# A change to a kernel

A Trainium2 kernel in Tile for eight cores. Each change is traced through the code before it is run; then its result is given, and at the end why.

## The inputs

From the reference program:

~~~python
D_MODEL = 1024
BATCH = 1
SEQ = 512
DEPTH = 1
GRID_W = 64
CTX_LEN = 256
N_MIXERS = 4
MIX_WIDTH = D_MODEL
GROUP_WIDTH = MIX_WIDTH // N_MIXERS
HEAD_DIM = 64
NA_HEADS = GROUP_WIDTH // HEAD_DIM
FOURIER_HEADS = GROUP_WIDTH // HEAD_DIM
CONV_K = 3
POOL_WINDOWS = (2, 4, 8, 16)
POOL_GROUPS = len(POOL_WINDOWS)
POOL_GROUP = GROUP_WIDTH // POOL_GROUPS
WIN_ROWS = 8
WIN_COLS = 16
N_PROJ_CHUNKS = 8
IN_COLS = N_PROJ_CHUNKS * GROUP_WIDTH
N_EXPERTS = 16
N_EXPERT_GROUPS = 4
EXPERTS_PER_GROUP = N_EXPERTS // N_EXPERT_GROUPS
TOP_K = 2
MOE_HIDDEN = D_MODEL // 2
EPS = 1e-6
kernel_name = "hybrid_parallel_mixer_dit_block"
F32 = jnp.float32
_drawn_inputs = setup_float32
def setup_float32(seed: int = 0) -> dict:
    key = jax.random.key(0)
    ks = jax.random.split(key, 22)
    nrm = lambda k, shape, s: jax.random.normal(k, shape, F32) * s
    return {
        "x": nrm(ks[0], (BATCH, SEQ, D_MODEL), 1.0),
        "c": nrm(ks[1], (BATCH, D_MODEL), 1.0),
        "ctx": nrm(ks[2], (BATCH, CTX_LEN, D_MODEL), 1.0),
        "c_ctx": nrm(ks[3], (D_MODEL,), 1.0),
        "ada_w": nrm(ks[4], (DEPTH, D_MODEL, 6 * D_MODEL), 0.5 * D_MODEL ** -0.5),
        "ada_b": nrm(ks[5], (DEPTH, 6 * D_MODEL), 0.02),
        "norm1_g": 1.0 + nrm(ks[6], (DEPTH, D_MODEL), 0.02),
        "norm2_g": 1.0 + nrm(ks[7], (DEPTH, D_MODEL), 0.02),
        "w_in": nrm(ks[8], (DEPTH, D_MODEL, IN_COLS), D_MODEL ** -0.5),
        "conv_w": nrm(ks[9], (DEPTH, CONV_K, GROUP_WIDTH), CONV_K ** -0.5),
        "pool_w": nrm(ks[10], (DEPTH, POOL_GROUPS, POOL_GROUP, POOL_GROUP), POOL_GROUP ** -0.5),
        "pool_scale": 1.0 + nrm(ks[11], (DEPTH, GROUP_WIDTH), 0.1),
        "na_rpb": nrm(ks[12], (DEPTH, NA_HEADS, 2 * WIN_ROWS - 1, 2 * WIN_COLS - 1), 0.1),
        "w_out": nrm(ks[13], (DEPTH, MIX_WIDTH, D_MODEL), MIX_WIDTH ** -0.5),
        "router_w": nrm(ks[14], (D_MODEL, N_EXPERTS), D_MODEL ** -0.5),
        "router_b": nrm(ks[15], (N_EXPERTS,), 0.01),
        "moe_w1": nrm(ks[16], (DEPTH, N_EXPERTS, D_MODEL, MOE_HIDDEN), D_MODEL ** -0.5),
        "moe_w3": nrm(ks[17], (DEPTH, N_EXPERTS, D_MODEL, MOE_HIDDEN), D_MODEL ** -0.5),
        "moe_w2": nrm(ks[18], (DEPTH, N_EXPERTS, MOE_HIDDEN, D_MODEL), MOE_HIDDEN ** -0.5),
        "final_g": 1.0 + nrm(ks[19], (D_MODEL,), 0.02),
    }
def setup_float32(seed=0):
    import zlib
    import numpy as np
    out = dict(_drawn_inputs(seed))
    spreads = {}
    factors = {'norm1_g': 3.277,
     'pool_scale': 2.789,
     'na_rpb': 47.022,
     'final_g': 8.111,
     'norm2_g': 8.0,
     'router_b': 8.0}
    for name, (base, spread) in spreads.items():
        noise = np.random.default_rng([zlib.crc32(name.encode()), seed]).standard_normal(out[name].shape)
        drawn = base * np.exp(spread * noise) if base else spread * noise
        out[name] = __import__('jax').numpy.asarray(drawn.astype(out[name].dtype))
    for name, factor in factors.items():
        out[name] = (out[name] * factor).astype(out[name].dtype)
    return out
def setup_inputs():
    return {k: jnp.asarray(v).astype(jnp.bfloat16) for k, v in setup_float32(0).items()}
~~~

## The kernel

This version passes the check below. Parts that the changes do not touch are left out, as marked.

~~~python
import numpy as np
import ml_dtypes
import concourse.bass as bass
from concourse import mybir
DT = mybir.dt
F32, BF16, F16, I32 = DT.float32, DT.bfloat16, DT.float16, DT.int32
ALU = mybir.AluOpType
ACTF = mybir.ActivationFunctionType
AX = mybir.AxisListType
GROUPS = [list(range(8))]
BIG = 1.0e30
EPS = 1e-6
OWN = 260
PADW = 2
def input_shard_spec():
    ax = ("core_a", "core_b", "hbm")
    return {
        "c": (None, ax),
        "c_ctx": (ax,),
        "ada_w": (None, ax, None),
        "moe_w1": (None, ax, None, None),
        "moe_w3": (None, ax, None, None),
        "moe_w2": (None, ax, None, None),
    }
def _split_bf16(a):
    hi = a.astype(np.float32).astype(ml_dtypes.bfloat16)
    lo = (a - hi.astype(np.float64)).astype(np.float32).astype(ml_dtypes.bfloat16)
    return hi, lo
def _tables():
    t = np.arange(512)
    band = np.zeros((8, 512, 256), np.float32)
    rcnt = np.zeros((8, 256), np.float32)
    flags = np.zeros((8, 128, 4), np.float32)
    for pid in range(8):
        h, b = pid // 2, pid % 2
        w = 2 << h
        own = 256 * b + np.arange(256)
        lo, hi = np.maximum(own - w // 2, 0), np.minimum(own + w // 2, 512)
        cnt = (hi - lo).astype(np.float32)
        m = ((t[:, None] >= lo[None]) & (t[:, None] < hi[None])).astype(np.float32)
        m[own, np.arange(256)] -= cnt
        band[pid] = m
        rcnt[pid] = 1.0 / cnt
        flags[pid, :, 0] = b
        flags[pid, :, 1] = 1 - b
        flags[pid, :, 2] = np.where(np.arange(128) % 2 == 1, 1 - 2 * b, 1)
    d = np.arange(64)
    ang = 2 * np.pi * np.outer(d, d) / 64
    c, s = np.cos(ang) / 8, np.sin(ang) / 8
    hd = np.stack([np.concatenate(z, 1) for z in ((c, s), (-s, c), (s, -c))], 1)
    hd = np.stack(_split_bf16(hd), 2)
    ang = 2 * np.pi * np.outer(np.arange(128), np.arange(256)) / 512
    dft = np.stack([np.cos(ang), -np.sin(ang)], 1) / np.sqrt(512)
    dft = np.stack(_split_bf16(dft), 2)
    col = np.arange(64)
    start = np.clip(col - 8, 0, 48)
    ok = (col[None] >= start[:, None]) & (col[None] < start[:, None] + 16)
    mask = np.where(ok, 0.0, -BIG).astype(np.float32)[::-1]
    mask = np.concatenate([mask, mask], 0)
    tri = np.triu(np.ones((128, 128), np.float32), 1)
    iot = np.broadcast_to(np.arange(128, dtype=np.float32)[None], (128, 128))
    bf = ml_dtypes.bfloat16
    flip = np.kron(np.eye(2), np.eye(64)[::-1]).astype(np.float32) * 8.0
    sel = np.zeros((128, 2, 2, 64), np.float32)
    for p in range(128):
        for q in range(2):
            for h in range(2):
                sel[p, q, h, h * 32 + q * 16 + p % 16] = 1.0
    cb = np.concatenate([np.eye(128, dtype=np.float32), tri, np.ones((128, 128), np.float32), iot, flip, mask, sel.reshape(128, 256)], 1).astype(bf)
    pair = np.tile(np.kron(np.ones((2, 2)), np.eye(32)), (2, 1)).astype(np.float32)
    rsel = np.zeros((128, 256), np.float32)
    rsel[0:2, 0:128] = 1.0
    rsel[2:4, 128:256] = 1.0
    cf = np.concatenate([np.eye(128, dtype=np.float32), np.ones((128, 128), np.float32), pair, np.zeros((128, 20)), rsel], 1)
    band = band.reshape(8, 4, 128, 256).transpose(0, 2, 1, 3).reshape(8, 128, 1024).astype(bf)
    dft = np.broadcast_to(dft.reshape(1, 128, 1024), (8, 128, 1024)).astype(bf)
    hd = np.broadcast_to(np.concatenate([hd.reshape(64, 768)] * 2, 0)[None], (8, 128, 768)).astype(bf)
    perf = np.concatenate([flags, np.broadcast_to(rcnt[:, None], (8, 128, 256))], 2)
    return dict(
        perb=np.ascontiguousarray(np.concatenate([band, dft, hd], 2)), perf=np.ascontiguousarray(perf.astype(np.float32)),
        cb=np.ascontiguousarray(cb), cf=np.ascontiguousarray(cf.astype(np.float32)),
    )
def kernel(tc, ins, outs):
    nc = tc.nc
    out = outs[0]
    T = {k: nc.inline_tensor(v, name="tab_" + k) for k, v in _tables().items()}
    pid = nc.partition_id()
    hh = pid // 2
    bb = pid % 2
    ET = mybir.EngineType
    with (
        tc.sbuf_pool(name="sb", bufs=1) as sb,
        tc.psum_pool(name="pp", bufs=1) as pp,
        tc.tile_pool(name="dr", bufs=1, space=bass.MemoryType.DRAM) as dr,
        tc.manual_schedule(engines={ET.PE, ET.Activation, ET.DVE, ET.SP, ET.Pool}),
    ):
        early = tc.sbuf_pool(name="early", bufs=1)
        cur = [early.__enter__()]
        def S(name, shape, dt=F32, tag=None):
            return cur[0].tile(shape, dt, name=name, tag=tag or name)
        def K(name, shape, dt=F32):
            return sb.tile(shape, dt, name=name)
        cnt = [0]
        def P(bank, shape, dt=F32):
            cnt[0] += 1
            return pp.tile(shape, dt, name=f"ps{cnt[0]}", offset=2048 * bank)
        V, A, G, PE, SY = nc.vector, nc.scalar, nc.gpsimd, nc.tensor, nc.sync
        LO, HI = slice(0, 64), slice(64, 128)
        PASS3 = ((0, 0), (1, 0), (0, 1))
        def bc(ap, shape):
            return ap.to_broadcast(shape) if hasattr(ap, "to_broadcast") else ap.broadcast_to(shape)
        def after(ins, on):
            tc.add_manual_dep(ins.ins if hasattr(ins, "ins") else ins, (on.ins if hasattr(on, "ins") else on).name,
                              mybir.DependencyInfo(mybir.DependencyClass.Sync, mybir.DependencyReason.DATA), reason="queue order")
        def exchange(dst, src, kind, pattern, stream=None, **kw):
            with tc.collective(replica_groups=GROUPS, shared_outs=[dst], sems=1, stream=stream) as cc:
                (recv,) = cc.sems
                cc.remote_dma_broadcast_einops(dst, src, remote_sem=recv, **{kind: pattern}, **kw)
                cc.wait_inc(recv, 16, acquire=[dst])
        cvec = S("cvec", [128, 2], BF16)
        ada = S("ada", [128, 2048], BF16)
# ... lines 122 to 127 left out
        G.dma_start(out=nv[16:64], in_=ins["ada_b"][:, :].rearrange("o (r p) -> (o r) p", p=128))
        G.dma_start(out=nv[0:8], in_=ins["norm1_g"][:, :].rearrange("o (r p) -> (o r) p", p=128))
        G.dma_start(out=nv[8:16], in_=ins["norm2_g"][:, :].rearrange("o (r p) -> (o r) p", p=128))
        ma1 = S("ma1", [128, 8, 64])
        first = tc.collective(replica_groups=GROUPS, shared_outs=[ma1[:]], sems=1)
        fcc = first.__enter__()
        SY.dma_start(out=cvec[:, 0:1], in_=ins["c"][0, :].rearrange("(p o) -> p o", o=1))
        SY.dma_start(out=cvec[:, 1:2], in_=ins["c_ctx"][:].rearrange("(p o) -> p o", o=1))
# ... lines 136 to 142 left out
        G.dma_start(out=rp[:, 48:79], in_=ins["na_rpb"][0, bass.ds(hh, 1), :, :].rearrange("o a b -> (o a) b"))
        wi = ins["w_in"][0, :, :].rearrange("(k p) (c g) -> p k c g", p=128, c=8)
        def w_load(js, k0, k1, dep, q):
            for j in js:
                ch = (2, 4, 7, 5, 0, 1, 3, 6)[j]
                after(q.dma_start(out=wsb[:, k0:k1, j, :], in_=wi[:, k0:k1, ch, hs]), dep)
        dum = S("dum", [1, 2])
        V.memset(dum[:], 0.0)
        A.activation(dum[:], dum[:], ACTF.Exp)
        warm = S("warm", [128, 512], BF16, tag="PT")
        V.memset(warm[:], 0.0)
        identb, trib, onesb, iotb = cb[:, 0:128], cb[:, 128:256], cb[:, 256:384], cb[:, 384:512]
        flipb, maskb = cb[:, 512:640], cb[:, 640:704]
        selb = cb[:, 704:960].rearrange("p (q h c) -> p q h c", q=2, h=2)
        pairf = cf[0:64, 0:64]
        identf_t = K("identf", [128, 128])
        identf = identf_t[:]
        onesf = K("onesf", [128, 128])
        G.memset(onesf[:], 1.0)
        def warm_pe(bank, n):
            pw_ = P(bank, [128, 512])
            for _ in range(n):
                PE.matmul(pw_[:], warm[:, 0:128], warm[:], start=True, stop=True)
        warm_pe(7, 5)
        sil = S("sil", [128, 2])
        A.activation(sil[:], cvec[:], ACTF.Exp, scale=-1.0)
        V.tensor_scalar(sil[:], sil[:], 1.0, None, op0=ALU.add)
        V.reciprocal(sil[:], sil[:])
        V.tensor_mul(sil[:], sil[:], cvec[:])
# ... lines 172 to 175 left out
        for j in range(16):
            PE.matmul(pm[:, j, :], ada[:, j * 128:(j + 1) * 128], cact[:].rearrange("p l v -> p (l v)"), start=True, stop=True)
        mp1 = S("mp1", [128, 64])
        mp1_done = V.tensor_copy(mp1[:], pm[:].rearrange("p j f -> p (j f)"))
        warm_pe(7, 4)
        fcc.remote_dma_broadcast_einops(ma1[:], mp1[:], remote_sem=fcc.sems[0], repeat="R p f -> S p R f")
        fcc.wait_inc(fcc.sems[0], 16, acquire=[ma1[:]])
        first.__exit__(None, None, None)
        w_load((0, 1, 2, 3), 0, 4, mp1_done, SY)
        w_load((0, 1, 2, 3), 4, 8, mp1_done, SY)
# ... lines 186 to 188 left out
        RB = S("RB", [128, 512 + 2 * PADW])
        RBc = S("RBc", [128, 256])
        G.memset(RB[:, 0:PADW], 0.0)
        G.memset(RB[:, 512 + PADW:], 0.0)
        mhalf = K("mhalf", [128, 8])
        G.memset(mhalf[:], -0.5)
        FILL = 3.0e30
        mxt = K("mxt", [64, 2, 16])
        G.memset(mxt[:], FILL)
        gpad = K("gpad", [64, 16])
        G.memset(gpad[:, 4:8], -BIG)
        G.memset(gpad[:, 8:16], FILL)
        mbt = K("mbt", [64, 24])
        G.memset(mbt[:], FILL)
        br128 = S("br128", [128, 128])
        G.memset(br128[:], 0.0)
        G.tensor_copy(identf, identb)
        cT = S("cT", [128, 8, 256], BF16)
        ss = S("ss", [128, 6])
        rstd = S("rstd", [128, 6])
        junk = S("junk", [128, 1024], BF16, tag="pr0")
        vT = K("vT", [128, 64])
        def square(a):
            src = xs[:, a] if a < 4 else cs[:, a - 4]
            A.activation(junk[:], src, ACTF.Square, accum_out=ss[:, a:a + 1])
        def flip_in(a, bank):
            src = xs[:, a] if a < 4 else cs[:, a - 4]
            pt = P(bank, [128, 8, 128], BF16)
            for k in range(8):
                PE.transpose(pt[:, k, :], src[:, k * 128:(k + 1) * 128], identb)
            return pt
        def flip_out(a, pt):
            dst = xT[:, :, PADW + a * 128:PADW + (a + 1) * 128] if a < 4 else cT[:, :, (a - 4) * 128:(a - 3) * 128]
            return V.tensor_copy(dst, pt[:])
        pv = P(1, [128, 64], BF16)
        PE.transpose(pv[:], nv[:], identb[0:64, 0:64])
        pts = [flip_in(a, 2 + a) for a in range(4)]
        for a in range(4):
# ... lines 227 to 232 left out
        rscr = dr.tile([20, 127], BF16, name="rscr")
# ... lines 234 to 236 left out
        for i in range(4):
            src = rscr[7 - i:15 - i, :]
            src = bass.AP(src.tensor, src.offset, [[1, 64], [127, 8], [1, 64]])
            SY.dma_start(out=braw[64 * (i % 2):64 * (i % 2) + 64, i // 2], in_=src)
        ada2 = S("ada2", [128, 4096], BF16, tag="xs")
        SY.dma_start(out=ada2[:], in_=ins["ada_w"][0, :, 2048:6144])
# ... lines 243 to 262 left out
        for m in range(4):
            SY.dma_start(out=wo[64 * (m % 2):64 * (m % 2) + 64, :, m // 2, :], in_=wov[m])
        fgr = K("fgr", [64, 512], BF16)
        for h in range(2):
            SY.dma_start(out=fgr[32 * h:32 * h + 32], in_=ins["final_g"][h * 512:(h + 1) * 512].rearrange("(o c) -> o c", o=1).to_broadcast([32, 512]))
        w1 = K("w1", [128, 2, 8, 512], BF16)
        w3 = K("w3", [128, 2, 8, 512], BF16)
        w2 = K("w2", [128, 2, 4, 1024], BF16)
        mod1 = S("mod1", [128, 16, 2])
        m1v = ma1[:].rearrange("p r (j l v) -> p j v r l", j=16, l=2)
        for v in range(2):
            V.tensor_reduce(mod1[:, :, v], m1v[:, :, v], axis=AX.XY, op=ALU.add)
        V.tensor_tensor(mod1[:], mod1[:], bc(vT[:, 16:32].rearrange("p (j o) -> p j o", o=1), [128, 16, 2]), op=ALU.add)
        gain = S("gain", [128, 8, 2])
# ... lines 277 to 292 left out
        def bias_cols(ms):
            for m in ms:
                sl_, v = ((slice(4, 6), 0), (slice(0, 2), 0), (slice(2, 4), 0), (slice(2, 4), 1))[m]
                for k in range(8):
                    PE.matmul(pbc[:, m, :], wsb[:, k, sl_, :], shl[:, k, v, :], start=k == 0, stop=k == 7)
        def bias_out(sl_):
            V.tensor_copy(bcol[:, sl_], pbc[:, sl_, 1])
            V.tensor_tensor(bcol[:, sl_], pbc[:, sl_, 0], bcol[:, sl_], op=ALU.add)
        own = lambda k: xT[:, k, bass.ds(bb * 256, OWN)]
        def w_group(k, sl_):
            A.activation(wh[:, k, sl_], wsb[:, k, sl_], ACTF.Copy, scale=gain[:, k, 0:1])
            V.scalar_tensor_tensor(wl[:, k, sl_], wsb[:, k, sl_], gain[:, k, 0:1], wh[:, k, sl_], op0=ALU.mult, op1=ALU.subtract)
        def hilo(f):
            for wt in (wh, wl):
                f(wt)
# ... lines 308 to 323 left out
        ks = S("ks", [128, 2, 768], BF16)
        def hi_part(dh, src, bias):
            A.activation(dh, src, ACTF.Identity, bias=bias)
        def lo_part(dl, dh, src, bias):
            V.scalar_tensor_tensor(dl, src, bias, dh, op0=ALU.add, op1=ALU.subtract)
        for k in range(4):
# ... lines 330 to 368 left out
        scc.remote_dma_broadcast_einops(ma2[:], mp2[:], remote_sem=scc.sems[0], repeat="R p f -> S p R f")
        scc.wait_inc(scc.sems[0], 16, acquire=[ma2[:]])
        second.__exit__(None, None, None)
        for k in range(8):
# ... lines 373 to 394 left out
        A.activation(uA[LO], tA[LO], ACTF.Identity, bias=bcol[LO, 0:1])
# ... lines 396 to 410 left out
        def vp_mm(a):
            for k in range(8):
                for wt in (wh, wl):
                    PE.matmul(pVP[:, a, :], xT[:, k, PADW + a * 128:PADW + (a + 1) * 128], wt[:, k, 6:8, :],
                              start=k == 0 and wt is wh, stop=k == 7 and wt is wl)
        def vp_out(a):
            V.scalar_tensor_tensor(uV[:, a], pVP[:, a], rstd[:, a:a + 1], br128[:], op0=ALU.mult, op1=ALU.add)
# ... lines 418 to 436 left out
        def four(m, terms):
            seq = [(src, tb, l, tl) for (src, tb) in terms for (l, tl) in PASS3]
            for i, (src, tb, l, tl) in enumerate(seq):
                PE.matmul(pV4[:, m, :], fs[:, l, src * 128:(src + 1) * 128], hd[:, tb, tl, :], start=i == 0, stop=i == len(seq) - 1)
# ... lines 441 to 453 left out
        def smax(i):
            V.tensor_reduce(nm[i][:], pS[i][:], axis=AX.X, op=ALU.max, negate=True)
            V.tensor_scalar(nm[i][:], nm[i][:], 0.125, None, op0=ALU.mult)
            A.activation(prs_[i][:], pS[i][:], ACTF.Exp, bias=nm[i][:], scale=0.125, accum_out=den[i][:])
        def sden(i):
            V.reciprocal(den[i][:], den[i][:])
            V.tensor_scalar(dd[i][:], identf, den[i][:], None, op0=ALU.mult)
# ... lines 461 to 466 left out
        mod2 = K("mod2", [128, 32])
# ... lines 468 to 489 left out
        cc = ex.__enter__()
# ... lines 491 to 502 left out
        g2r = K("g2r", [128, 1024])
        gain2 = K("gain2", [128, 8])
# ... lines 505 to 512 left out
        PT = S("PT", [128, 6, 2, 256], BF16)
        def probs_pe(i, g, bank):
            pt = P(bank, [128, 3, 128])
            for j in range(3):
                PE.matmul(pt[:, j, :], prs_[i][:, (g * 3 + j) * 128:(g * 3 + j + 1) * 128], dd[i][:], start=True, stop=True)
            return pt
        def probs_hi(i, g, pt):
            A.copy(PT[:, g * 3:g * 3 + 3, 0, i * 128:(i + 1) * 128], pt[:])
        def probs_lo(i, g, pt):
            V.tensor_tensor(PT[:, g * 3:g * 3 + 3, 1, i * 128:(i + 1) * 128], pt[:], PT[:, g * 3:g * 3 + 3, 0, i * 128:(i + 1) * 128], op=ALU.subtract)
        pt00 = probs_pe(0, 0, 3)
# ... lines 524 to 588 left out
        for a in range(2):
            cc.wait_inc(cc.sems[a], 16, acquire=[yr[a][:]])
        ex.__exit__(None, None, None)
        for e in range(2):
# ... lines 593 to 595 left out
        def wo_mm(a, m):
            for i, (h, l) in enumerate([(h, l) for h in range(4) for l in range(2)]):
                PE.matmul(pX[m // 2][:, m % 2, :], wo[:, h, a, m * 128:(m + 1) * 128], yv[a][:, h, l, :, :],
                          start=a == 0 and m % 2 == 0 and i == 0, stop=a == 1 and m % 2 == 1 and i == 7, skip_group_check=True)
# ... lines 600 to 610 left out
        hsend = S("hsend", [64, 1024], BF16)
        ga = S("ga", [128, 4, 1024], BF16)
        gg_ = S("gg_", [128, 4, 17])
        ex = tc.collective(replica_groups=GROUPS, shared_outs=[ga[:], gg_[:]], sems=2, stream=None)
        cc = ex.__enter__()
        def flips(g):
            for m in (2 * g, 2 * g + 1):
                PE.transpose(ph[:, m, :], x1b[:, m], identb)
        def logits(g):
            for m in (2 * g, 2 * g + 1):
                PE.matmul(plog[:, 0:16], x1[:, m], rwg[:, m], start=m == 0, stop=False, skip_group_check=True)
                PE.matmul(plog[:, 16:17], sq[:, m], onesf[:, 0:1], start=False, stop=m == 7, skip_group_check=True)
        for g in range(4):
            gg = slice(2 * g, 2 * g + 2)
            for m in (2 * g, 2 * g + 1):
                wo_mm(1, m)
            for m in (2 * g, 2 * g + 1):
                V.scalar_tensor_tensor(x1[:, m], pX[g][:, m % 2], mod2[:, m:m + 1], x0v[:, m], op0=ALU.mult, op1=ALU.add)
            A.copy(x1b[:, gg], x1[:, gg])
            G.tensor_tensor(sq[:, gg], x1[:, gg], x1[:, gg], op=ALU.mult)
            if g >= 2:
                flips(g - 2)
                logits(g - 2)
            if g == 3:
                A.copy(hsend[:, 0:512], ph[:, 0:4].rearrange("p k c -> p (k c)"))
        flips(2)
        flips(3)
        V.tensor_copy(hsend[:, 512:1024], ph[:, 4:8].rearrange("p k c -> p (k c)"))
        cc.remote_dma_broadcast_einops(ga[:], hsend[:], remote_sem=cc.sems[0], repeat="R (q p) f -> S (R p) q f", sizes=dict(q=4))
        logits(2)
        logits(3)
        gs_ = S("gs_", [64, 17])
        rt = gs_[:, 16:17]
        V.tensor_scalar(rt, plog[:, 16:17], 1.0 / 1024, EPS, op0=ALU.mult, op1=ALU.add)
        G.tensor_tensor(rt, rt, mhalf[0:64, 0:1], op=ALU.pow)
        s = S("s", [64, 16])
        V.scalar_tensor_tensor(s[:], plog[:, 0:16], rt, rconst[:], op0=ALU.mult, op1=ALU.add)
        A.activation(s[:], s[:], ACTF.Exp, scale=-1.0)
        V.tensor_scalar(s[:], s[:], 1.0, None, op0=ALU.add)
        V.reciprocal(s[:], s[:])
        b8 = S("b8", [64, 4, 2, 4])
# ... lines 652 to 655 left out
        V.tensor_tensor(pr6[:], bc(b8[:, :, 0:1, :], [64, 4, 2, 4]), sh_, op=ALU.add)
        V.tensor_reduce(gpad[:, 0:4], pr6[:], axis=AX.XY, op=ALU.max)
        V.max(mxt[:, 0, 7:15], gpad[:, 0:8])
        grp = S("grp", [64, 16])
        V.match_replace(grp[:, 0:15], mxt[:, 0, 0:8], gpad[:, 0:15], BIG)
        V.scalar_tensor_tensor(mbt[:, 0:16].rearrange("p (g e) -> p g e", g=4), bc(grp[:, 0:4].rearrange("p (g o) -> p g o", o=1), [64, 4, 4]), 0.5 * BIG,
                               b8[:, :, 0, :], op0=ALU.subtract, op1=ALU.min)
        V.max(mxt[:, 1, 6:14], mbt[:, 0:16])
        sel = S("sel", [64, 24])
        V.match_replace(sel[:, 0:22], mxt[:, 1, 0:8], mbt[:, 0:22], BIG)
        gt = S("gt", [64, 16])
        gsum = S("gsum", [64, 1])
        V.scalar_tensor_tensor(gt[:], sel[:, 0:16], BIG, s[:], op0=ALU.is_equal, op1=ALU.mult)
        V.tensor_reduce(gsum[:], gt[:], axis=AX.X, op=ALU.add)
        V.reciprocal(gsum[:], gsum[:])
        V.tensor_scalar(gs_[:, 0:16], gt[:], gsum[:], None, op0=ALU.mult)
        cc.remote_dma_broadcast_einops(gg_[:], gs_[:], remote_sem=cc.sems[1], repeat="R (q p) f -> S (R p) q f", sizes=dict(q=4))
        cc.wait_inc(cc.sems[0], 16, acquire=[ga[:]])
        cc.wait_inc(cc.sems[1], 16, acquire=[gg_[:]])
        ex.__exit__(None, None, None)
        dum2 = S("dum2", [1, 1])
        A.activation(dum2[:], s[0:1, 0:1], ACTF.Silu)
        x1r = [S(f"x1r{b}", [64, 512]) for b in range(2)]
        for b in range(2):
            px = P(b, [64, 512])
            for m in range(8):
                h = m // 4
                PE.matmul(px[32 * h:32 * h + 32, (m % 4) * 128:(m % 4 + 1) * 128], x1[:, m, 32 * b:32 * b + 32], identf, start=True, stop=True)
            A.copy(x1r[b][:], px[:])
        for g in range(2):
            pg = P(2 + g, [128, 512])
            for k in range(4):
                PE.matmul(pg[:, k * 128:(k + 1) * 128], mod2[:, 24 + 4 * g + k:25 + 4 * g + k].to_broadcast([128, 128]), identf, start=True, stop=True)
            A.copy(g2r[:, g * 512:(g + 1) * 512], pg[:])
        gsel = S("gsel", [128, 4, 2])
        V.tensor_copy(gsel[:], gg_[:, :, bass.ds(pid * 2, 2)])
        msk = S("msk", [128, 4, 2], BF16)
        V.tensor_scalar(msk[:], gsel[:], 0.0, None, op0=ALU.is_gt)
        ppos = P(5, [128, 5, 2])
        PE.matmul(ppos[:, 0:4], trib, msk[:], start=True, stop=False, skip_group_check=True)
        for q in range(4):
            PE.matmul(ppos[:, q + 1:5], onesb, bc(msk[:, q:q + 1], [128, 4 - q, 2]), start=False, stop=q == 3, skip_group_check=True)
        pos = S("pos", [128, 4, 2])
        nmk = S("nmk", [128, 4, 2])
        V.tensor_scalar(nmk[:], gsel[:], 0.0, 2048.0, op0=ALU.is_le, op1=ALU.mult)
        V.tensor_tensor(pos[:], ppos[:, 0:4], nmk[:], op=ALU.add)
        cnti = S("cnti", [1, 3], I32)
        part = [S(f"part{b}", [128, 2, 1024], BF16) for b in range(2)]
        def moe(es, base, first, tag):
            n = len(es)
            w = 128 * n
            so = S(f"so{tag}", [128, 4, n, 128], BF16, tag="so" if first else "sox")
            sg = S(f"sg{tag}", [128, 4, n, 128], BF16, tag="sg" if first else "sgx")
            ps_ = pos
            if base:
                ps_ = S(f"posb{tag}", [128, 4, 2], tag="posb")
                V.tensor_scalar(ps_[:], pos[:], -float(base), None, op0=ALU.add)
            hT = S(f"hT{tag}", [128, 8, w], BF16, tag="hT" if first else "hTx")
            per = 512 // w
            phs = [P(j, [128, per, w]) for j in range(8 // per)]
            for q in range(4):
                for i, e in enumerate(es):
                    V.tensor_scalar(so[:, q, i], iotb, ps_[:, q, e:e + 1], gg_[:, q, 16:17], op0=ALU.is_equal, op1=ALU.mult)
                for m in range(8):
                    PE.matmul(phs[m // per][:, m % per], ga[:, q, m * 128:(m + 1) * 128], so[:, q].rearrange("p e s -> p (e s)"),
                              start=q == 0 and m % per == 0, stop=q == 3 and m % per == per - 1, skip_group_check=True)
            for i, e in enumerate(es):
                for q in range(4):
                    G.tensor_scalar(sg[:, q, i], iotb, ps_[:, q, e:e + 1], gsel[:, q, e:e + 1], op0=ALU.is_equal, op1=ALU.mult)
            for m in range(8):
                src = phs[m // per][:, m % per]
                if (m // per) % 2:
                    V.tensor_scalar(hT[:, m], src, gain2[:, m:m + 1], mod2[:, 8 + m:9 + m], op0=ALU.mult, op1=ALU.add)
                else:
                    A.activation(hT[:, m], src, ACTF.Identity, scale=gain2[:, m:m + 1], bias=mod2[:, 8 + m:9 + m])
            if first:
                V.tensor_copy(cnti[:, 0:2], ppos[0:1, 4])
                V.tensor_reduce(cnti[:, 2:3], ppos[0:1, 4], axis=AX.X, op=ALU.max)
            yg = S(f"yg{tag}", [128, n, 1024], BF16, tag="yg" if first else "ygx")
            hes = []
            for i, e in enumerate(es):
                pu, pg_ = P(4 + 2 * (i % 2), [128, 4, 128]), P(5 + 2 * (i % 2), [128, 4, 128])
                for (pt, wt) in ((pu, w1), (pg_, w3)):
                    for k in range(8):
                        for m in range(4):
                            PE.matmul(pt[:, m, :], wt[:, e, k, m * 128:(m + 1) * 128], hT[:, k, i * 128:(i + 1) * 128],
                                      start=k == 0 and m == 0, stop=k == 7 and m == 3, skip_group_check=True)
                sl = S(f"sl{tag}{i}", [128, 4, 128], tag=f"sl{i}" if first else "slx")
                A.activation(sl[:], pu[:], ACTF.Silu)
                he = S(f"he{tag}{i}", [128, 4, 128], BF16, tag=f"he{i}" if first else "hex")
                V.tensor_tensor(he[:], sl[:], pg_[:], op=ALU.mult)
                hes.append(he)
            sgT = S(f"sgT{tag}", [128, n, 4, 128], BF16, tag="sgT" if first else "sgTx")
            for i in range(n):
                pt = P(i, [128, 4, 128], BF16)
                for q in range(4):
                    PE.transpose(pt[:, q, :], sg[:, q, i], identb)
                A.copy(sgT[:, i], pt[:])
            for i, e in enumerate(es):
                for g in range(2):
                    py = P(2 + g + 2 * (i % 2) if first else 6 + g, [128, 512])
                    for m in range(4):
                        PE.matmul(py[:], hes[i][:, m, :], w2[:, e, m, g * 512:(g + 1) * 512], start=m == 0, stop=m == 3)
                    V.tensor_tensor(yg[:, i, g * 512:(g + 1) * 512], py[:], g2r[:, g * 512:(g + 1) * 512], op=ALU.mult)
            for q in range(4):
                for g in range(2):
                    po = P(((6, 7, 0, 1) if first else (4, 5, 0, 1))[(2 * q + g) % 4], [128, 512])
                    for i in range(n):
                        PE.matmul(po[:], sgT[:, i, q, :], yg[:, i, g * 512:(g + 1) * 512], start=i == 0, stop=i == n - 1)
                    dst = part[q // 2][:, q % 2, g * 512:(g + 1) * 512]
                    if not first:
                        V.tensor_tensor(dst, po[:], dst, op=ALU.add)
                    elif g:
                        V.tensor_copy(dst, po[:])
                    else:
                        A.copy(dst, po[:])
        moe([0, 1], 0, True, "s")
        pf = [P(2 + b, [64, 512]) for b in range(2)]
        for b in range(2):
            PE.matmul(pf[b][:], identf[0:64, 0:64], x1r[b][:], start=True, stop=False, skip_group_check=True)
        cmax = nc.values_load(cnti[0:1, 2:3], min_val=0, max_val=512)
        with tc.If(cmax > 128):
            for e in range(2):
                cv = nc.values_load(cnti[0:1, e:e + 1], min_val=0, max_val=512)
                with tc.If(cv > 128):
                    moe([e], 128, False, f"a{e}")
                    with tc.If(cv > 256):
                        moe([e], 256, False, f"b{e}")
                        with tc.If(cv > 384):
                            moe([e], 384, False, f"c{e}")
        fr = [S(f"fr{b}", [128, 2, 1024], BF16) for b in range(2)]
        allo = [S(f"allo{b}", [64, 8, 512], BF16) for b in range(2)]
        with tc.collective(replica_groups=GROUPS, shared_outs=[fr[0][:], fr[1][:]], sems=2, stream="c") as cc:
            for b in range(2):
                cc.remote_dma_broadcast_einops(fr[b][:], part[b][:], remote_sem=cc.sems[b], rearrange="R (S p) q f -> S (R p) q f")
            for b in range(2):
                cc.wait_inc(cc.sems[b], 16, acquire=[fr[b][:]])
        with tc.collective(replica_groups=GROUPS, shared_outs=[allo[0][:], allo[1][:]], sems=2, stream="b") as cc:
            for b in range(2):
                for n, (q, h) in enumerate([(q, h) for q in range(2) for h in range(2)]):
                    PE.matmul(pf[b][:], selb[:, q, h], fr[b][:, q, h * 512:(h + 1) * 512], start=False, stop=n == 3, skip_group_check=True)
                ssf, rf = S(f"ssf{b}", [64, 1]), S(f"rf{b}", [64, 1])
                junk2 = S(f"junk2{b}", [64, 512])
                A.activation(junk2[:], pf[b][:], ACTF.Square, accum_out=ssf[:])
                pss = P(4 + b, [64, 1])
                PE.matmul(pss[:], pairf, ssf[:], start=True, stop=True)
                V.tensor_scalar(rf[:], pss[:], 1.0 / 1024, EPS, op0=ALU.mult, op1=ALU.add)
                G.tensor_tensor(rf[:], rf[:], mhalf[0:64, 0:1], op=ALU.pow)
                xo2 = S(f"xo2{b}", [64, 512], BF16)
                V.scalar_tensor_tensor(xo2[:], pf[b][:], rf[:], fgr[:], op0=ALU.mult, op1=ALU.mult)
                cc.remote_dma_broadcast_einops(allo[b][:], xo2[:], remote_sem=cc.sems[b], repeat="R p f -> S p R f")
            for b in range(2):
                cc.wait_inc(cc.sems[b], 16, acquire=[allo[b][:]])
        for b in range(2):
            ov = out[0, 256 * b:256 * b + 256, :].rearrange("(r i) (h c) -> h i r c", r=8, h=2)
            for h in range(2):
                (SY if b == 0 or h == 0 else A).dma_start(out=ov[h], in_=allo[b][32 * h:32 * h + 32])
        late.__exit__(None, None, None)
~~~

## The check

Each version is built for the chip and then run in the instruction-level simulator with its race detector on. The run must end, and the outputs must be finite and agree with the reference within bounds. A version can fail by a data race, a semaphore race, a deadlock, NaN or inf, wrong values, a read of memory that it has not written, or a refusal by the build. The simulator fills memory that was never written with NaN and refuses most reads of bytes that still belong to an earlier tile. Tile gives a tile its slot at its first write; tiles of one tag take their slots in the order in which the code first writes them, while other ready work may be reordered; a deadlock over slots is found when the kernel is built.

## Change 1, to the kernel above

~~~diff
--- before.py
+++ after.py
@@ -82,6 +82,7 @@
     )
 def kernel(tc, ins, outs):
     nc = tc.nc
+    CAP = 192
     out = outs[0]
     T = {k: nc.inline_tensor(v, name="tab_" + k) for k, v in _tables().items()}
     pid = nc.partition_id()
@@ -203,6 +204,9 @@
         br128 = S("br128", [128, 128])
         G.memset(br128[:], 0.0)
         G.tensor_copy(identf, identb)
+        iot = K("iot", [128, CAP], BF16)
+        G.tensor_copy(iot[:, 0:128], iotb)
+        G.tensor_scalar(iot[:, 128:CAP], iotb[:, 0:CAP - 128], 128.0, None, op0=ALU.add)
         cT = S("cT", [128, 8, 256], BF16)
         ss = S("ss", [128, 6])
         rstd = S("rstd", [128, 6])
@@ -699,90 +703,156 @@
         nmk = S("nmk", [128, 4, 2])
         V.tensor_scalar(nmk[:], gsel[:], 0.0, 2048.0, op0=ALU.is_le, op1=ALU.mult)
         V.tensor_tensor(pos[:], ppos[:, 0:4], nmk[:], op=ALU.add)
-        cnti = S("cnti", [1, 3], I32)
+        cntf = S("cntf", [1, 2])
+        cnti = S("cnti", [1, 8], I32)
+        A.copy(cntf[:], ppos[0:1, 4])
+        G.tensor_scalar(cnti[:, 0:2], cntf[:], float(CAP), 1.0, op0=ALU.min, op1=ALU.max)
+        big = S("big", [1, 2])
+        G.tensor_scalar(big[:], cntf[:], 128.0, 511.0, op0=ALU.is_gt, op1=ALU.mult)
+        G.tensor_scalar(cnti[:, 2:4], big[:], 1.0, None, op0=ALU.add)
+        G.tensor_tensor(big[:, 0:1], big[:, 0:1], big[:, 1:2], op=ALU.max)
+        G.tensor_scalar(cnti[:, 4:5], big[:, 0:1], 1.0, None, op0=ALU.add)
+        G.tensor_tensor(cnti[:, 5:6], cntf[:, 0:1], cntf[:, 1:2], op=ALU.max)
+        G.tensor_copy(cnti[:, 6:8], cntf[:])
         part = [S(f"part{b}", [128, 2, 1024], BF16) for b in range(2)]
-        def moe(es, base, first, tag):
-            n = len(es)
-            w = 128 * n
-            so = S(f"so{tag}", [128, 4, n, 128], BF16, tag="so" if first else "sox")
-            sg = S(f"sg{tag}", [128, 4, n, 128], BF16, tag="sg" if first else "sgx")
-            ps_ = pos
-            if base:
-                ps_ = S(f"posb{tag}", [128, 4, 2], tag="posb")
-                V.tensor_scalar(ps_[:], pos[:], -float(base), None, op0=ALU.add)
-            hT = S(f"hT{tag}", [128, 8, w], BF16, tag="hT" if first else "hTx")
-            per = 512 // w
-            phs = [P(j, [128, per, w]) for j in range(8 // per)]
+        so = S("so", [128, 4, 2, CAP], BF16)
+        sg = S("sg", [128, 4, 3, 128], BF16)
+        hT = S("hT", [128, 8, 2, CAP], BF16)
+        phs = [P(m, [128, 2, CAP]) for m in range(8)]
+        regs = [PE.shape_register(i) for i in range(5)]
+        for q in range(4):
+            for e in range(2):
+                V.tensor_scalar(so[:, q, e], iot[:], pos[:, q, e:e + 1], gg_[:, q, 16:17], op0=ALU.is_equal, op1=ALU.mult)
+            if q == 1:
+                cs_ = [PE.value_load(cnti[0:1, n:n + 1], min_val=1, max_val=CAP if n < 2 else 512) for n in range(5)]
+                PE.move_shape(regs[0:2], [[(1, cs_[n])] for n in range(2)])
+                PE.move_shape(regs[2:5], [[(1, cs_[n])] for n in range(2, 5)])
+            for m in range(8):
+                w_ = ga[:, q, m * 128:(m + 1) * 128]
+                if q == 0:
+                    PE.matmul(phs[m][:].rearrange("p e s -> p (e s)"), w_, so[:, q].rearrange("p e s -> p (e s)"), start=True, stop=False, skip_group_check=True)
+                else:
+                    for e in range(2):
+                        PE.matmul(phs[m][:, e].shape_from_register(regs[e]), w_, so[:, q, e].shape_from_register(regs[e]),
+                                  start=False, stop=q == 3 and e == 1, skip_group_check=True)
+        for e in range(2):
             for q in range(4):
-                for i, e in enumerate(es):
-                    V.tensor_scalar(so[:, q, i], iotb, ps_[:, q, e:e + 1], gg_[:, q, 16:17], op0=ALU.is_equal, op1=ALU.mult)
+                G.tensor_scalar(sg[:, q, e], iotb, pos[:, q, e:e + 1], gsel[:, q, e:e + 1], op0=ALU.is_equal, op1=ALU.mult)
+        for m in range(8):
+            if m % 2:
+                V.tensor_scalar(hT[:, m], phs[m][:], gain2[:, m:m + 1], mod2[:, 8 + m:9 + m], op0=ALU.mult, op1=ALU.add)
+            else:
+                A.activation(hT[:, m], phs[m][:], ACTF.Identity, scale=gain2[:, m:m + 1], bias=mod2[:, 8 + m:9 + m])
+        for e in range(2):
+            for q in range(4):
+                V.tensor_scalar(sg[:, q, 2, 64 * e:64 * e + 64], iot[:, 128:CAP], pos[:, q, e:e + 1], gsel[:, q, e:e + 1], op0=ALU.is_equal, op1=ALU.mult)
+        hes = []
+        for e in range(2):
+            pu, pg_ = P(4 * e, [128, 4, 256]), P(4 * e + 2, [128, 4, 256])
+            for (pt, wt) in ((pu, w1), (pg_, w3)):
+                for k in range(8):
+                    for m in range(4):
+                        o_, i_ = pt[:, m, 0:CAP], hT[:, k, e]
+                        if k:
+                            o_, i_ = o_.shape_from_register(regs[e]), i_.shape_from_register(regs[e])
+                        PE.matmul(o_, wt[:, e, k, m * 128:(m + 1) * 128], i_, start=k == 0 and m % 2 == 0, stop=k == 7 and m % 2 == 1, skip_group_check=True)
+            sl = S(f"sl{e}", [128, 4, CAP])
+            A.activation(sl[:], pu[:, :, 0:CAP], ACTF.Silu)
+            he = S(f"he{e}", [128, 4, CAP], BF16)
+            V.tensor_tensor(he[:], sl[:], pg_[:, :, 0:CAP], op=ALU.mult)
+            hes.append(he)
+        sgT = S("sgT", [128, 3, 4, 128], BF16)
+        yg = S("yg", [128, 3, 1024], BF16)
+        def sg_flip(blks, bank):
+            pt = P(bank, [128, len(blks), 4, 128], BF16)
+            for n, bl in enumerate(blks):
+                for q in range(4):
+                    PE.transpose(pt[:, n, q, :], sg[:, q, bl], identb)
+            A.copy(sgT[:, blks[0]:blks[-1] + 1], pt[:])
+        def yg_out(py, bl, g):
+            V.tensor_tensor(yg[:, bl, g * 512:(g + 1) * 512], py[:], g2r[:, g * 512:(g + 1) * 512], op=ALU.mult)
+        sg_flip((0, 1), 2)
+        sg_flip((2,), 3)
+        for e in range(2):
+            for g in range(2):
+                py = P(4 * e + g, [128, 512])
+                for m in range(4):
+                    PE.matmul(py[:], hes[e][:, m, 0:128], w2[:, e, m, g * 512:(g + 1) * 512], start=m == 0, stop=m == 3)
+                yg_out(py, e, g)
+        for g in range(2):
+            py = P(6 + g, [128, 512])
+            for e in range(2):
+                for m in range(4):
+                    PE.matmul(py[64 * e:64 * e + 64, :].shape_from_register(regs[2 + e]), hes[e][:, m, 128:CAP],
+                              w2[:, e, m, g * 512:(g + 1) * 512].shape_from_register(regs[2 + e]), start=m == 0, stop=m == 3, skip_group_check=True)
+            yg_out(py, 2, g)
+        for q in range(4):
+            for g in range(2):
+                po = P((0, 1, 4, 5)[(2 * q + g) % 4], [128, 512])
+                gc = slice(g * 512, (g + 1) * 512)
+                PE.matmul(po[:], sgT[:, 0, q, :], yg[:, 0, gc], start=True, stop=False, skip_group_check=True)
+                PE.matmul(po[:].shape_from_register(regs[4]), sgT[:, 2, q, :], yg[:, 2, gc].shape_from_register(regs[4]), start=False, stop=False, skip_group_check=True)
+                PE.matmul(po[:], sgT[:, 1, q, :], yg[:, 1, gc], start=False, stop=True, skip_group_check=True)
+                dst = part[q // 2][:, q % 2, gc]
+                if g:
+                    V.tensor_copy(dst, po[:])
+                else:
+                    A.copy(dst, po[:])
+        def moe(e, base, tag):
+            so = S(f"so{tag}", [128, 4, 128], BF16, tag="sox")
+            sg = S(f"sg{tag}", [128, 4, 128], BF16, tag="sgx")
+            pb = S(f"posb{tag}", [128, 4], tag="posb")
+            V.tensor_scalar(pb[:], pos[:, :, e], -float(base), None, op0=ALU.add)
+            hT = S(f"hT{tag}", [128, 8, 128], BF16, tag="hTx")
+            phs = [P(j, [128, 4, 128]) for j in range(2)]
+            for q in range(4):
+                V.tensor_scalar(so[:, q], iotb, pb[:, q:q + 1], gg_[:, q, 16:17], op0=ALU.is_equal, op1=ALU.mult)
+                V.tensor_scalar(sg[:, q], iotb, pb[:, q:q + 1], gsel[:, q, e:e + 1], op0=ALU.is_equal, op1=ALU.mult)
                 for m in range(8):
-                    PE.matmul(phs[m // per][:, m % per], ga[:, q, m * 128:(m + 1) * 128], so[:, q].rearrange("p e s -> p (e s)"),
-                              start=q == 0 and m % per == 0, stop=q == 3 and m % per == per - 1, skip_group_check=True)
-            for i, e in enumerate(es):
-                for q in range(4):
-                    G.tensor_scalar(sg[:, q, i], iotb, ps_[:, q, e:e + 1], gsel[:, q, e:e + 1], op0=ALU.is_equal, op1=ALU.mult)
+                    PE.matmul(phs[m // 4][:, m % 4], ga[:, q, m * 128:(m + 1) * 128], so[:, q],
+                              start=q == 0 and m % 4 == 0, stop=q == 3 and m % 4 == 3, skip_group_check=True)
             for m in range(8):
-                src = phs[m // per][:, m % per]
-                if (m // per) % 2:
-                    V.tensor_scalar(hT[:, m], src, gain2[:, m:m + 1], mod2[:, 8 + m:9 + m], op0=ALU.mult, op1=ALU.add)
-                else:
-                    A.activation(hT[:, m], src, ACTF.Identity, scale=gain2[:, m:m + 1], bias=mod2[:, 8 + m:9 + m])
-            if first:
-                V.tensor_copy(cnti[:, 0:2], ppos[0:1, 4])
-                V.tensor_reduce(cnti[:, 2:3], ppos[0:1, 4], axis=AX.X, op=ALU.max)
-            yg = S(f"yg{tag}", [128, n, 1024], BF16, tag="yg" if first else "ygx")
-            hes = []
-            for i, e in enumerate(es):
-                pu, pg_ = P(4 + 2 * (i % 2), [128, 4, 128]), P(5 + 2 * (i % 2), [128, 4, 128])
-                for (pt, wt) in ((pu, w1), (pg_, w3)):
-                    for k in range(8):
-                        for m in range(4):
-                            PE.matmul(pt[:, m, :], wt[:, e, k, m * 128:(m + 1) * 128], hT[:, k, i * 128:(i + 1) * 128],
-                                      start=k == 0 and m == 0, stop=k == 7 and m == 3, skip_group_check=True)
-                sl = S(f"sl{tag}{i}", [128, 4, 128], tag=f"sl{i}" if first else "slx")
-                A.activation(sl[:], pu[:], ACTF.Silu)
-                he = S(f"he{tag}{i}", [128, 4, 128], BF16, tag=f"he{i}" if first else "hex")
-                V.tensor_tensor(he[:], sl[:], pg_[:], op=ALU.mult)
-                hes.append(he)
-            sgT = S(f"sgT{tag}", [128, n, 4, 128], BF16, tag="sgT" if first else "sgTx")
-            for i in range(n):
-                pt = P(i, [128, 4, 128], BF16)
-                for q in range(4):
-                    PE.transpose(pt[:, q, :], sg[:, q, i], identb)
-                A.copy(sgT[:, i], pt[:])
-            for i, e in enumerate(es):
-                for g in range(2):
-                    py = P(2 + g + 2 * (i % 2) if first else 6 + g, [128, 512])
+                V.tensor_scalar(hT[:, m], phs[m // 4][:, m % 4], gain2[:, m:m + 1], mod2[:, 8 + m:9 + m], op0=ALU.mult, op1=ALU.add)
+            pu, pg_ = P(4, [128, 4, 128]), P(5, [128, 4, 128])
+            for (pt, wt) in ((pu, w1), (pg_, w3)):
+                for k in range(8):
                     for m in range(4):
-                        PE.matmul(py[:], hes[i][:, m, :], w2[:, e, m, g * 512:(g + 1) * 512], start=m == 0, stop=m == 3)
-                    V.tensor_tensor(yg[:, i, g * 512:(g + 1) * 512], py[:], g2r[:, g * 512:(g + 1) * 512], op=ALU.mult)
+                        PE.matmul(pt[:, m, :], wt[:, e, k, m * 128:(m + 1) * 128], hT[:, k],
+                                  start=k == 0 and m == 0, stop=k == 7 and m == 3, skip_group_check=True)
+            sl = S(f"sl{tag}", [128, 4, 128], tag="slx")
+            A.activation(sl[:], pu[:], ACTF.Silu)
+            he = S(f"he{tag}", [128, 4, 128], BF16, tag="hex")
+            V.tensor_tensor(he[:], sl[:], pg_[:], op=ALU.mult)
+            sgT = S(f"sgT{tag}", [128, 4, 128], BF16, tag="sgTx")
+            yg = S(f"yg{tag}", [128, 1024], BF16, tag="ygx")
+            pt = P(0, [128, 4, 128], BF16)
+            for q in range(4):
+                PE.transpose(pt[:, q, :], sg[:, q], identb)
+            A.copy(sgT[:], pt[:])
+            for g in range(2):
+                py = P(6 + g, [128, 512])
+                for m in range(4):
+                    PE.matmul(py[:], he[:, m, :], w2[:, e, m, g * 512:(g + 1) * 512], start=m == 0, stop=m == 3)
+                V.tensor_tensor(yg[:, g * 512:(g + 1) * 512], py[:], g2r[:, g * 512:(g + 1) * 512], op=ALU.mult)
             for q in range(4):
                 for g in range(2):
-                    po = P(((6, 7, 0, 1) if first else (4, 5, 0, 1))[(2 * q + g) % 4], [128, 512])
-                    for i in range(n):
-                        PE.matmul(po[:], sgT[:, i, q, :], yg[:, i, g * 512:(g + 1) * 512], start=i == 0, stop=i == n - 1)
+                    po = P((4, 5, 0, 1)[(2 * q + g) % 4], [128, 512])
+                    PE.matmul(po[:], sgT[:, q, :], yg[:, g * 512:(g + 1) * 512], start=True, stop=True)
                     dst = part[q // 2][:, q % 2, g * 512:(g + 1) * 512]
-                    if not first:
-                        V.tensor_tensor(dst, po[:], dst, op=ALU.add)
-                    elif g:
-                        V.tensor_copy(dst, po[:])
-                    else:
-                        A.copy(dst, po[:])
-        moe([0, 1], 0, True, "s")
+                    V.tensor_tensor(dst, po[:], dst, op=ALU.add)
         pf = [P(2 + b, [64, 512]) for b in range(2)]
         for b in range(2):
             PE.matmul(pf[b][:], identf[0:64, 0:64], x1r[b][:], start=True, stop=False, skip_group_check=True)
-        cmax = nc.values_load(cnti[0:1, 2:3], min_val=0, max_val=512)
-        with tc.If(cmax > 128):
+        cmax = nc.values_load(cnti[0:1, 5:6], min_val=0, max_val=512)
+        with tc.If(cmax > CAP):
             for e in range(2):
-                cv = nc.values_load(cnti[0:1, e:e + 1], min_val=0, max_val=512)
-                with tc.If(cv > 128):
-                    moe([e], 128, False, f"a{e}")
-                    with tc.If(cv > 256):
-                        moe([e], 256, False, f"b{e}")
-                        with tc.If(cv > 384):
-                            moe([e], 384, False, f"c{e}")
+                cv = nc.values_load(cnti[0:1, 6 + e:7 + e], min_val=0, max_val=512)
+                with tc.If(cv > CAP):
+                    moe(e, CAP, f"a{e}")
+                    with tc.If(cv > CAP + 128):
+                        moe(e, CAP + 128, f"b{e}")
+                        with tc.If(cv > CAP + 256):
+                            moe(e, CAP + 256, f"c{e}")
         fr = [S(f"fr{b}", [128, 2, 1024], BF16) for b in range(2)]
         allo = [S(f"allo{b}", [64, 8, 512], BF16) for b in range(2)]
         with tc.collective(replica_groups=GROUPS, shared_outs=[fr[0][:], fr[1][:]], sems=2, stream="c") as cc:
~~~

### Trace

1. Hunks in order.
- Hunk 1: `CAP = 192`.
- Hunk 2: new SBUF tile `iot` [128,192] BF16, written by GpSimd from `iotb`.
- Hunk 3a: `cntf`, `big`, and `cnti` widened from 3 to 8 columns.
- Hunk 3b: gather into `phs`, eight tiles on banks 0 to 7, with PE shape registers `regs[0:5]`.
- Hunk 3c: `sg` with three blocks, `hT`, and the expert MLP on banks 4e to 4e+3.
- Hunk 3d: `sg_flip` on banks 2 and 3; `py` on banks 0, 1, 4, 5 for the full blocks and 6, 7 for the shared tail block; `po` on 0, 1, 4, 5.
- Hunk 3e: overflow `moe(e, base, tag)` with tags sox, sgx, posb, hTx, slx, hex, sgTx, ygx; the `tc.If` conditions read `cnti` columns 5 to 7.

2. `iot`: columns 0:128 are copied from `iotb` and 128:192 are 0..63 plus 128. Integers up to 191 are exact in BF16. GpSimd touches SBUF only. All 192 columns are written before `so` reads them.

3. Counts. `A.copy(cntf[:], ppos[0:1, 4])` reads PSUM on ScalarE, which is allowed, and GpSimd then works from the SBUF copy, as it must, since the Trainium skill's PSUM page states that GpSimd cannot touch PSUM. For counts 64 and 150: columns 0:2 become 64, 150; `big` is 0, 511; columns 2:4 become 1, 512; column 4 is 512; column 5 is 150; columns 6:8 are 64, 150. For 64 and 70: columns 2:5 are 1, 1, 1. A count of 0 gives 1 through the max. All lie within the `value_load` bounds, and columns 0 to 7 are all written before any load.

4. Gather. Does `phs` fit, and is every column written? [128,2,192] fp32 is 1536 bytes, one bank. Bank 5 held `ppos`; its readers `pos` and `cntf` are traced earlier, so the PE can wait on them without a cycle. At q=0, a matmul with `start=True` writes all 384 columns. At q=1, registers load, then each expert adds only its first count columns; q=2 and q=3 do the same. Unselected tokens have `pos` raised by 2048, so `so` is zero in slots at or past the count, and the skipped columns would have added zero. Each m has its own bank, so one start clears only its own bits. Values are right.

5. `hT` reads all of `phs[m]`, all written at q=0. Even m goes to ScalarE, odd to VectorE; one PSUM input each. Fine.

6. `sg`: blocks 0 and 1 compare with 0..127. Block 2 puts expert e's positions 128..191 in columns 64e:64e+64, from the 64-wide `iot[:, 128:CAP]`. All three blocks are covered for all q before the transposes.

7. MLP. `pu` [128,4,256] fp32 takes two banks, m=0,1 in the first and m=2,3 in the second. At k=0, `start` is set for m=0 and m=2, once per bank; m=1 and m=3 find cleared bits and overwrite. At k=0 the full 192 columns are written, and only k=1..7 use `regs[e]`. Columns past the count hold the k=0 partial sum: finite, and selected by no row of `sgT`. Reads stay at `0:CAP`, so columns 192..255 of each slice are not read. One PSUM input in the `he` multiply.

8. `sg_flip((0, 1), 2)`: 2*4*128 BF16 is 2048 bytes, one bank; block 2 takes 1024 bytes of bank 3. `sgT[:, 0:2]` and `[:, 2:3]` are filled. The full-block `py` tiles (512 columns, m=0..3, start at m=0) are written whole before `yg_out`.

9. The tail block: are all of its bytes written? The lines are `py = P(6 + g, [128, 512])`, then `PE.matmul(py[64 * e:64 * e + 64, :].shape_from_register(regs[2 + e]), ...)` with `start=m == 0`, then `yg_out(py, 2, g)`, which is `V.tensor_tensor(yg[:, bl, ...], py[:], ...)`.
- Register 2+e holds 512 only if the count of expert e exceeds 128, else 1.
- For counts 64 and 70, g=0: e=0, m=0..3 write partitions 0..63, column 0 alone; e=1 writes partitions 64..127, column 0 alone. Columns 1..511 of this `py` are written by nothing.
- VectorE then reads all [128,512] of it.
- No full-width first matmul stands here, unlike q=0 in the gather, k=0 in the MLP and the first `po` matmul.

10. Must a count at or below 128 occur? There are 512 tokens and two selections each: 1024 over 16 experts, mean 64. At most seven experts can exceed 128, so at least nine use the value 1 on their half. Some core certainly reaches the partial write.

11. What lies in columns 1..511 of bank 6? The last tile there was `pg_` of e=1, `P(6, [128, 4, 256])`, banks 6 and 7, which holds the w3 product. Those bytes belong to that tile or to still earlier ones, as the new `py` has not written them. The check refuses most reads of bytes that still belong to an earlier tile. Bank 7 for g=1 is the same.

12. Would the values survive if the read were allowed? With `regs[4]` at 1, the `po` matmul takes only column 0 of `yg[:, 2]`, which is valid. With one expert big, `regs[4]` is 512 and the other half's stale rows meet zero rows of `sgT`; finite stale data adds zero. So arithmetic would hold; the fault lies in the read itself.

13. `po`: the first matmul is 512 wide with start, the middle one register-wide, the last full with stop. Banks 0, 1, 4, 5 cycle, with each earlier tile copied out. Values are sound.

14. Overflow. Bases 192, 320, 448 with conditions `cv > CAP`, `> 320`, `> 448` cover counts to 512. Banks 0, 1, 4 to 7 avoid `pf` on 2 and 3. Each overflow PSUM tile is written whole before its read.

15. Space: `so`, `sg` and `sgT` grow by 1 KiB each, `hT`, `yg`, the two `sl` and the two `he` together by 7 KiB, `iot` by 384 bytes, about 10 KiB. The total cannot be formed, as parts are left out.

16. Weighing. The stale read of `py` in banks 6 and 7 is met on any schedule, on every core where an expert takes at most 128 tokens, and before any output is compared. Nothing traced earlier fails. The remaining doubt is whether the register-shaped write is counted by its actual width; if it were counted as full, the values would hold. The forecast is a refused read of an earlier tile's data at `yg_out(py, 2, g)`.

Verdict before the run: it reads memory that it has not written, or goes out of bounds (chance of passing: 13 in 100).

### Result

The version was refused by the build.

~~~text
AssertionError: tensor_tensor on nc.gpsimd: max with in0 dt.float32, in1 dt.float32 and out dt.float32 has no Pool-engine datapath: with a floating-point out the Pool engine runs only pow, or add, subtract and mult on floating-point inputs (neuron-cc: NCC_IBIR766 "the Pool engine only supports pow/add/subtract/mult for float TensorTensor", or NCC_IXCG966 / NCC_IXCG083 when in0 is a 32- or 64-bit integer); use nc.vector.tensor_tensor
~~~

## Trying a fix

The message refuses a GpSimd `tensor_tensor` with `max` whose two inputs and output are all float32: Pool has no datapath for it, and a float output allows only pow, add, subtract and mult. The added line `G.tensor_tensor(big[:, 0:1], big[:, 0:1], big[:, 1:2], op=ALU.max)` fits exactly, since `big` is a float32 tile. Step 3 followed its arithmetic, 0 and 511 giving 511, without testing the operation on that engine. The line that fills `cnti[:, 5:6]` also asks GpSimd for a `max` of two float32 inputs, with an int32 output. It stands later, so the build had not reached it. A repair can put both maxima on an engine that runs them as `tensor_tensor`. VectorE does, as the message advises, and no count or column needs to change. The neighbouring `tensor_scalar` lines before the refused one were accepted and stay on GpSimd.

~~~diff
--- before.py
+++ after.py
@@ -711,7 +711,7 @@
         G.tensor_scalar(big[:], cntf[:], 128.0, 511.0, op0=ALU.is_gt, op1=ALU.mult)
         G.tensor_scalar(cnti[:, 2:4], big[:], 1.0, None, op0=ALU.add)
-        G.tensor_tensor(big[:, 0:1], big[:, 0:1], big[:, 1:2], op=ALU.max)
+        V.tensor_tensor(big[:, 0:1], big[:, 0:1], big[:, 1:2], op=ALU.max)
         G.tensor_scalar(cnti[:, 4:5], big[:, 0:1], 1.0, None, op0=ALU.add)
-        G.tensor_tensor(cnti[:, 5:6], cntf[:, 0:1], cntf[:, 1:2], op=ALU.max)
+        V.tensor_tensor(cnti[:, 5:6], cntf[:, 0:1], cntf[:, 1:2], op=ALU.max)
         G.tensor_copy(cnti[:, 6:8], cntf[:])
         part = [S(f"part{b}", [128, 2, 1024], BF16) for b in range(2)]
~~~

VectorE takes both maxima on SBUF operands starting at partition 0, and the values 1 or 512 and the larger count stay the same. VectorE now waits for GpSimd's `big`, which waits only for ScalarE's `cntf`, so no cycle arises. No space is added. The main risk is the hidden one of step 9: `yg_out(py, 2, g)` reads 512 columns where a count at or below 128 writes one. Register shapes are a smaller risk, leaving the outcome near even. Chance of passing: 50 in 100.

The patched version was refused by the build.

~~~text
   AssertionError: this matmul with shape_from_register operands is refused. Verified on hardware, with 128 partitions in rhs and in out at tile_position (0, 0): bf16 without a perf_mode; fp8 DoubleRow / DoubleRowSwInterleave without is_transpose. Got perf_mode=None, rhs dtype bfloat16, 128 partitions in rhs and 64 in out at (0, 0), is_transpose=false on TRN2
~~~

### A second try, on top of the first

The run shows the first fault gone: both maxima build on VectorE. Another refusal that it hid now appears. A bfloat16 matmul with `shape_from_register` operands needs 128 partitions in `rhs` and in `out`; this one has 64 in `out` at (0, 0). That is the added tail matmul at e=0, into `py[64 * e:64 * e + 64, :]`. For e=1 the output also has 64 partitions, so the same rule bars it. The gather and `o_` matmuls were accepted, and the `po` matmul writes 128 partitions. A repair needs a fixed shape here, or a 128-row output per expert, which would need zero-padded copies of `he`. The fixed shape is smaller and leaves the shared tail block, `CAP` and the other register shapes intact. It also writes all 512 columns that `yg_out(py, 2, g)` reads, closing the gap of step 9.

~~~diff
--- before.py
+++ after.py
@@ -784,6 +784,6 @@
             for e in range(2):
                 for m in range(4):
-                    PE.matmul(py[64 * e:64 * e + 64, :].shape_from_register(regs[2 + e]), hes[e][:, m, 128:CAP],
-                              w2[:, e, m, g * 512:(g + 1) * 512].shape_from_register(regs[2 + e]), start=m == 0, stop=m == 3, skip_group_check=True)
+                    PE.matmul(py[64 * e:64 * e + 64, :], hes[e][:, m, 128:CAP],
+                              w2[:, e, m, g * 512:(g + 1) * 512], start=m == 0, stop=m == 3, skip_group_check=True)
             yg_out(py, 2, g)
         for q in range(4):
~~~

The two experts now write all 512 columns of separate 64-partition halves, and a start for one half clears bits only in its own quadrants. Tail rows past a count are finite, and `sgT` holds zeros for them. The remaining `po` register shape has 128 partitions on both sides. `regs[2]` and `regs[3]` are loaded but unused, which should be harmless. The SBUF total, with parts left out, and the run with register-held widths remain the doubts, so a pass is only somewhat likelier than not. Chance of passing: 66 in 100.

The patched version passed the check.

The run confirms that the build accepts the patched version and that its outputs agree; it was not run on a chip. The patch cures both build faults. It gives up the register widths of the tail matmuls, so `regs[2:4]` and `cnti[:, 2:4]` now serve no matmul and could be removed. No run tested alone the moved `cnti[:, 5:6]` maximum, or the read of step 9 before every column was written. The second try said that a 128-row output per expert would need zero-padded copies of `he`. It would not: `hes[e][:, m, 64:CAP]` is 128 slots wide, and each expert could write it to a `py` tile of its own.

## Why change 1 failed

The first rule comes from the builder: with a floating-point output, GpSimd's `tensor_tensor` has no `max`. Before the change `big` did not exist, and `V.tensor_reduce(cnti[:, 2:3], ppos[0:1, 4], axis=AX.X, op=ALU.max)` took the maximum on VectorE. The printed GpSimd `tensor_tensor` calls of the passing kernel used mult and pow, both allowed.

The second rule is also the builder's. A matmul whose width comes from a shape register is admitted only in forms verified on hardware, and in all of them, bf16 among them, both the moving operand and the output must span 128 partitions. The added tail matmuls put each expert in its own 64-partition half of `py`. The printed lines of the kernel before the change have no register-shaped matmul.

On a chip. The build refuses this version, so no program exists and nothing reaches a chip.

The trace in hindsight. Step 3 tested the memory of each operand and the counts, but assumed that each `op=` was legal for its instruction on that engine. Comparing the float `max` with the operations that Pool's `tensor_tensor` runs would have shown the refusal.

Step 9 quoted the tail matmul and counted partitions 0..63 and 64..127, but asked only which bytes were written, not whether a register shape is allowed on 64 output partitions. Step 16's "Nothing traced earlier fails" falls with step 3, since a refused build comes before any simulated read.

The fault forecast in steps 9 to 11 was never reached. By the printed code its count is right: with both counts at most 128, only column 0 of each half of `py` is written before `yg_out` reads everything. Whether the simulator would refuse that read was not run; the patched version writes all 512 columns and removes the question.

To carry over. When arithmetic moves to GpSimd, check the operation of each `tensor_tensor` against its dtypes as well as its memory: `max` with a float output is refused there and builds on VectorE. When a matmul takes its width from a register, check that `rhs` and `out` both have 128 partitions, and separately that every byte read later is written at the smallest width.
